# A change to a kernel

A Trainium2 kernel in Tile for eight cores. Each change is traced through the code before it is run; then its result is given, and at the end why.

## The inputs

From the reference program:

~~~python
D_MODEL = 1024
BATCH = 1
SEQ = 256
DEPTH = 2
MEM_LEN = 256
EPS = 1e-6
D_FF = 2816
CONV_WIDTH = 3
CONV_CH = D_MODEL // 2
SWA_HEADS = 8
SWA_KV_HEADS = 2
SWA_HEAD_DIM = 64
WINDOW = 128
MOBA_HEADS = 8
MOBA_KV_HEADS = 4
MOBA_HEAD_DIM = D_MODEL // MOBA_HEADS
MOBA_BLOCK = 256
MOBA_TOPK = 3
MOBA_Q_CHUNK = 16
REL_BUCKETS = 32
REL_MAX_DIST = 128
REL_HEADS = SWA_HEADS
XA_HEADS = 4
XA_HEAD_DIM = 128
XA_W = XA_HEADS * XA_HEAD_DIM
N_EVEN = (DEPTH + 1) // 2
N_ODD = DEPTH // 2
SWA_Q_W = SWA_HEADS * SWA_HEAD_DIM
SWA_KV_W = SWA_KV_HEADS * SWA_HEAD_DIM
EVEN_IN = 3 * CONV_CH + SWA_Q_W + 2 * SWA_KV_W
EVEN_MIX = CONV_CH + SWA_Q_W
MOBA_Q_W = MOBA_HEADS * MOBA_HEAD_DIM
MOBA_KV_W = MOBA_KV_HEADS * MOBA_HEAD_DIM
ODD_IN = MOBA_Q_W + 2 * MOBA_KV_W
kernel_name = 'hybrid_shortconv_swa_moba_macaron'
_drawn_inputs = setup_float32
def setup_float32(seed: int = 0) -> dict:
    key = jax.random.key(0)
    ks = jax.random.split(key, 32)
    f32 = jnp.float32
    def w(k, shape, fan_in):
        return jax.random.normal(k, shape, f32) * fan_in ** -0.5
    def gain(k, shape):
        return 1.0 + 0.02 * jax.random.normal(k, shape, f32)
    return {
        'x': jax.random.normal(ks[0], (BATCH, SEQ, D_MODEL), f32),
        'mem': jax.random.normal(ks[1], (BATCH, MEM_LEN, D_MODEL), f32),
        'ffn1_norm': gain(ks[2], (DEPTH, D_MODEL)),
        'ffn1_w_gate': w(ks[3], (DEPTH, D_MODEL, D_FF), D_MODEL),
        'ffn1_w_up': w(ks[4], (DEPTH, D_MODEL, D_FF), D_MODEL),
        'ffn1_w_down': w(ks[5], (DEPTH, D_FF, D_MODEL), D_FF),
        'mix_norm': gain(ks[6], (DEPTH, D_MODEL)),
        'ev_w_in': w(ks[7], (N_EVEN, D_MODEL, EVEN_IN), D_MODEL),
        'ev_conv_w': w(ks[8], (N_EVEN, CONV_WIDTH, CONV_CH), CONV_WIDTH),
        'ev_sinks': 0.5 * jax.random.normal(ks[9], (N_EVEN, SWA_HEADS), f32),
        'ev_w_out': w(ks[10], (N_EVEN, EVEN_MIX, D_MODEL), EVEN_MIX),
        'od_w_in': w(ks[11], (N_ODD, D_MODEL, ODD_IN), D_MODEL),
        'od_w_out': w(ks[12], (N_ODD, MOBA_Q_W, D_MODEL), MOBA_Q_W),
        'rel_bias': 0.2 * jax.random.normal(ks[13], (REL_BUCKETS, REL_HEADS), f32),
        'xa_norm': gain(ks[14], (DEPTH, D_MODEL)),
        'xa_w_q': w(ks[15], (DEPTH, D_MODEL, XA_W), D_MODEL),
        'xa_w_kv': w(ks[16], (DEPTH, D_MODEL, 2 * XA_W), D_MODEL),
        'xa_w_o': w(ks[17], (DEPTH, XA_W, D_MODEL), XA_W),
        'mem_norm': gain(ks[18], (D_MODEL,)),
        'ffn2_norm': gain(ks[19], (DEPTH, D_MODEL)),
        'ffn2_w_gate': w(ks[20], (DEPTH, D_MODEL, D_FF), D_MODEL),
        'ffn2_w_up': w(ks[21], (DEPTH, D_MODEL, D_FF), D_MODEL),
        'ffn2_w_down': w(ks[22], (DEPTH, D_FF, D_MODEL), D_FF),
        'final_norm': gain(ks[23], (D_MODEL,)),
    }
def setup_float32(seed=0):
    import zlib
    import numpy as np
    out = dict(_drawn_inputs(seed))
    spreads = {}
    factors = {'ffn1_norm': 4.157,
     'ev_sinks': 5.402,
     'xa_norm': 8.0,
     'mem_norm': 8.0,
     'ffn2_norm': 6.158,
     'final_norm': 2.901}
    for name, (base, spread) in spreads.items():
        noise = np.random.default_rng([zlib.crc32(name.encode()), seed]).standard_normal(out[name].shape)
        drawn = base * np.exp(spread * noise) if base else spread * noise
        out[name] = __import__('jax').numpy.asarray(drawn.astype(out[name].dtype))
    for name, factor in factors.items():
        out[name] = (out[name] * factor).astype(out[name].dtype)
    return out
def setup_inputs():
    return {k: jnp.asarray(v).astype(jnp.bfloat16) for k, v in setup_float32(0).items()}
~~~

## The kernel

This version passes the check below.

~~~python
import math
import ml_dtypes
import numpy as np
import concourse.bass as bass
from concourse import mybir
DT = mybir.dt.bfloat16
F32 = mybir.dt.float32
HF = mybir.dt.float16
ALU = mybir.AluOpType
ACTF = mybir.ActivationFunctionType
BF = ml_dtypes.bfloat16
ORDER = ""
LOG = []
FILL = 1.0
EIGHT = ("core_a", "core_b", "hbm")
GROUPS = [list(range(8))]
D, FF, KD, TOK, NG = 1024, 352, 8, 16, 2
FC = ((0, 128), (128, 128), (256, 96))
EPS = 1e-6
NEG = -1e30
def input_shard_spec():
    return {
        "ffn1_w_gate": (None, None, EIGHT),
        "ffn1_w_up": (None, None, EIGHT),
        "ffn1_w_down": (None, EIGHT, None),
        "ffn2_w_gate": (None, None, EIGHT),
        "ffn2_w_up": (None, None, EIGHT),
        "ffn2_w_down": (None, EIGHT, None),
        "ev_conv_w": (None, None, EIGHT),
        "ev_sinks": (None, EIGHT),
        "rel_bias": (None, EIGHT),
        "xa_w_kv": (None, None, EIGHT),
        "od_w_out": (None, EIGHT, None),
    }
def _rel_bucket(n):
    n = max(n, 0)
    if n < 16:
        return n
    big = 16 + int(np.float32(np.log(np.float32(n) / np.float32(16))) / np.float32(math.log(8.0)) * np.float32(16))
    return min(big, 31)
def _consts():
    ident = np.eye(128, dtype=np.float32)
    onehot = np.zeros((32, 384), np.float32)
    for col in range(384):
        onehot[_rel_bucket(255 - col), col] = 1.0
    dist = np.arange(128)[:, None] + 128 - np.arange(256)[None, :]
    swa = np.where((dist >= 0) & (dist < 128), 0.0, NEG).astype(np.float32)
    causal = np.where(dist >= 0, 0.0, NEG).astype(np.float32)
    masks = np.concatenate([swa, causal], axis=1).astype(BF)
    return ident.astype(BF), masks, onehot.astype(BF)
def kernel(tc, ins, outs):
    nc = tc.nc
    out = outs[0]
    PE, V, A, P, SP = nc.tensor, nc.vector, nc.scalar, nc.gpsimd, nc.sync
    pid = nc.sync.partition_id()
    ident_np, masks_np, onehot_np = _consts()
    ident_d = nc.inline_tensor(ident_np, name="ident_consts")
    masks_d = nc.inline_tensor(masks_np, name="mask_consts")
    onehot_d = nc.inline_tensor(onehot_np, name="onehot_consts")
    A.preload_act_table_set("natural_log_exp_and_others")
    from contextlib import ExitStack
    ctx = ExitStack()
    wp = ctx.enter_context(tc.sbuf_pool(name="weights", bufs=1))
    cp = ctx.enter_context(tc.sbuf_pool(name="consts", bufs=1))
    wk = ctx.enter_context(tc.sbuf_pool(name="work", bufs=1))
    ps_g = ctx.enter_context(tc.psum_pool(name="ps_g", bufs=1))
    ps_dn = ctx.enter_context(tc.psum_pool(name="ps_dn", bufs=1))
    def bank(which, g, shape, dtype=F32):
        return ps_g.tile(shape, dtype, name=f"b{which}{g}", tag=f"b{which}{g}")
    def work(g, name, shape, dtype=F32):
        return wk.tile(shape, dtype, name=name, tag=f"{name}{g}")
    identt = cp.tile([128, 128], DT, name="identt")
    ident = identt[:]
    masks = cp.tile([128, 512], DT, name="masks")
    mask_s, mask_c = masks[:, 0:256], masks[:, 256:512]
    dram = ctx.enter_context(tc.tile_pool(name="dram", bufs=1, space=bass.MemoryType.DRAM))
    bias_d = dram.tile([128, 384], DT, name="bias_d")
    onehot = cp.tile([32, 384], DT, name="onehot")
    table = cp.tile([32, 1], DT, name="table")
    ones = cp.tile([128, 128], DT, name="ones")
    xmin = cp.tile([64, D], DT, name="xmin")
    xin, min_ = xmin[0:32, :], xmin[32:64, :]
    gstage = cp.tile([83, 128], DT, name="gstage")
    gains = cp.tile([128, 83], F32, name="gains")
    sink_bf = cp.tile([128, 1], DT, name="sink_bf")
    sink = cp.tile([128, 1], F32, name="sink")
    nsink = cp.tile([128, 1], F32, name="nsink")
    xres = [cp.tile([128, KD, TOK], F32, name=f"xres{g}") for g in range(NG)]
    bias_s = cp.tile([128, 256], F32, name="bias_s")
    bias_c = cp.tile([128, 256], F32, name="bias_c")
    wg, wu, wd = {}, {}, {}
    for f in range(4):
        wg[f] = wp.tile([128, KD, FF], DT, name=f"wg{f}", tag=f"wg{f % 2}")
        wu[f] = wp.tile([128, KD, FF], DT, name=f"wu{f}", tag=f"wu{f % 2}")
        wd[f] = wp.tile([128, 3, D], DT, name=f"wd{f}", tag=f"wd{f % 2}")
    ev_in = wp.tile([128, KD, 384], DT, name="ev_in")
    od_in = wp.tile([128, KD, 384], DT, name="od_in")
    w_out = [wp.tile([128, D], DT, name=f"w_out{l}") for l in range(2)]
    xq = [wp.tile([128, KD, 512], DT, name=f"xq{l}", tag="xq") for l in range(2)]
    xo = [wp.tile([128, 4, D], DT, name=f"xo{l}", tag="xo") for l in range(2)]
    wkv = [wp.tile([128, KD, 128], DT, name=f"wkv{l}", tag="wkv") for l in range(2)]
    cb = ctx.enter_context(tc.sbuf_pool(name="coll", bufs=1))
    ag_all = [cb.tile([128, 8, 2, KD, TOK], HF, name=f"ag{g}") for g in range(NG)]
    ag = [t[:, 0:4].rearrange("p a j k t -> p (a j) k t") for t in ag_all]
    fin = [t[:, 4:8].rearrange("p a j k t -> p (a j k t)").bitcast(DT) for t in ag_all]
    rcv_f = [cb.tile([128, D], F32, name=f"rcvf{g}") for g in range(NG)]
    mem_ag = cb.tile([128, 8, 2, KD, 32], HF, name="mem_ag")
    kv_ag = [cb.tile([128, 8, 2 - l, 256], HF, name=f"kv_ag{l}") for l in range(2)]
    vx = [cb.tile([128, 2, 4, 128], HF, name=f"vx{l}") for l in range(2)]
    def kp(ap):
        return ap.rearrange("(k p) c -> p k c", p=128)
    def load_gu(f):
        n = "ffn1" if f % 2 == 0 else "ffn2"
        l = f // 2
        r = []
        for t, s in ((wg[f], ins[n + "_w_gate"]), (wu[f], ins[n + "_w_up"])):
            for h in range(2):
                r.append(lambda t=t, s=s, h=h: SP.dma_start(
                    out=t[:, 4 * h:4 * h + 4, :], in_=kp(s[l, 512 * h:512 * h + 512, :])))
        return [(0.36, d) for d in (r[0], r[2], r[1], r[3])]
    def load_d(f):
        n = "ffn1" if f % 2 == 0 else "ffn2"
        s = ins[n + "_w_down"]
        l = f // 2
        return [
            (0.52, lambda: SP.dma_start(out=wd[f][:, 0:2, :], in_=kp(s[l, 0:256, :]))),
            (0.2, lambda: SP.dma_start(out=wd[f][0:96, 2, :], in_=s[l, 256:352, :])),
        ]
    def dyn(dst, lo, src, start, width):
        return width / 512, lambda: SP.dma_start(out=dst[:, :, lo:lo + width], in_=kp(src[0, :, bass.ds(start, width)]))
    kv4 = (pid // 4) * 64
    kv2 = (pid // 2) * 128
    evw, odw = ins["ev_w_in"], ins["od_w_in"]
    load_ev = [dyn(ev_in, 64 * j, evw, pid * 64 + 512 * j, 64) for j in (2, 3)]
    load_ev += [dyn(ev_in, 256 + 64 * j, evw, kv4 + 2048 + 128 * j, 64) for j in range(2)]
    load_ev += [dyn(ev_in, 64 * j, evw, pid * 64 + 512 * j, 64) for j in (0, 1)]
    load_od = [dyn(od_in, 0, odw, pid * 128, 128)]
    load_od += [dyn(od_in, 128 + 128 * j, odw, kv2 + 1024 + 512 * j, 128) for j in range(2)]
    evo, odo = ins["ev_w_out"], ins["od_w_out"]
    load_evo = [
        (0.13, lambda q=q: SP.dma_start(out=w_out[0][64 * q:64 * q + 64, :], in_=evo[0, bass.ds(pid * 64 + 512 * q, 64), :]))
        for q in range(2)
    ]
    load_odo = [(0.26, lambda: SP.dma_start(out=w_out[1][:], in_=odo[0]))]
    def rows(dst, src, n):
        return [
            (n * src.shape[1] / 4096, lambda k=k: SP.dma_start(out=dst[:, k:k + n, :], in_=kp(src[128 * k:128 * k + 128 * n, :])))
            for k in range(0, src.shape[0] // 128, n)
        ]
    def load_xq(l):
        return rows(xq[l], ins["xa_w_q"][l], 4)
    def load_xo(l):
        return rows(xo[l], ins["xa_w_o"][l], 2)
    def load_kv(l):
        return rows(wkv[l], ins["xa_w_kv"][l], 8)
    queue = load_d(0) + [(0.13, lambda: SP.dma_start(out=masks[:], in_=masks_d[:, :]))] + load_kv(0) + load_ev + load_evo + load_xq(0) + load_xo(0)
    queue += load_gu(1) + load_d(1)
    queue += load_kv(1) + load_gu(2) + load_d(2) + load_od + load_odo + load_xq(1) + load_xo(1)
    queue += load_gu(3) + load_d(3)
    def after(d, first):
        tc.add_manual_dep(
            d.ins, first.ins.name,
            mybir.DependencyInfo(mybir.DependencyClass.Sync, mybir.DependencyReason.DATA),
            reason="pace weight loads")
    def issue(first, mb=0.75):
        while queue and mb > 0:
            size, start = queue.pop(0)
            after(start(), first)
            mb -= size
    V.memset(gstage[64:83, :], 0.0)
    for g in range(NG):
        SP.dma_start(out=xin[g * TOK:(g + 1) * TOK, :], in_=ins["x"][0, bass.ds(pid * TOK + g * 128, TOK), :])
    SP.dma_start(out=min_, in_=ins["mem"][0, bass.ds(pid * 32, 32), :])
    A.dma_start(out=identt[:], in_=ident_d[:, :])
    A.dma_start(out=gstage[0:16, :], in_=ins["ffn1_norm"][:, :].rearrange("l (k p) -> (l k) p", p=128))
    A.dma_start(out=gstage[64:72, :], in_=ins["mem_norm"][:].rearrange("(k p) -> k p", p=128))
    A.dma_start(out=gstage[16:32, :], in_=ins["mix_norm"][:, :].rearrange("l (k p) -> (l k) p", p=128))
    A.dma_start(out=gstage[32:48, :], in_=ins["xa_norm"][:, :].rearrange("l (k p) -> (l k) p", p=128))
    for h in range(2):
        for t, s in ((wg[0], ins["ffn1_w_gate"]), (wu[0], ins["ffn1_w_up"])):
            (SP.dma_start(out=t[:, 4 * h:4 * h + 4, :], in_=kp(s[0, 512 * h:512 * h + 512, :])))
    P.dma_start(out=gstage[48:64, :], in_=ins["ffn2_norm"][:, :].rearrange("l (k p) -> (l k) p", p=128))
    P.dma_start(out=gstage[72:80, :], in_=ins["final_norm"][:].rearrange("(k p) -> k p", p=128))
    P.dma_start(out=gstage[80:83, 0:64], in_=ins["ev_conv_w"][0])
    P.dma_start(out=table[:], in_=ins["rel_bias"][:, :])
    P.dma_start(out=onehot[:], in_=onehot_d[:, :])
    P.dma_start(out=sink_bf[:], in_=ins["ev_sinks"][0:1, 0:1].partition_broadcast(128))
    V.memset(ones[:], 1.0 / D)
    ident_h = cp.tile([128, 128], HF, name="ident_h")
    V.tensor_copy(out=ident_h[:], in_=ident)
    epst = cp.tile([128, 1], F32, name="epst")
    V.memset(epst[:], EPS)
    half = cp.tile([128, 128], HF, name="half")
    V.tensor_scalar(out=half[:], in0=ident, scalar1=0.5, scalar2=None, op0=ALU.mult)
    def gain(col):
        return gains[:, col * 8:col * 8 + 8]
    G_F1, G_MIX, G_XA, G_F2, G_MEM, G_FIN = (0, 1), (2, 3), (4, 5), (6, 7), 8, 9
    def split(src, dst, lo):
        V.tensor_copy(out=dst, in_=src)
        return V.tensor_tensor(out=lo, in0=src, in1=dst, op=ALU.subtract)
    def rmsnorm(g, gcol, dst, lo=None):
        x = xres[g]
        sq = work(g, "sq", [128, KD, TOK], DT)
        A.activation(sq[:], x[:], ACTF.Square)
        pss = bank("z", g, [128, TOK])
        for k in range(KD):
            PE.matmul(pss[:], ones[:], sq[:, k, :], start=(k == 0), stop=(k == KD - 1))
        xg = work(g, "xg", [128, KD, TOK])
        V.tensor_tensor(out=xg[:], in0=x[:], in1=gain(gcol).unsqueeze(2).to_broadcast([128, KD, TOK]), op=ALU.mult)
        yield 0.2, 1.0
        rstd = work(g, "rstd", [128, TOK])
        A.activation(rstd[:], pss[:], ACTF.Ln, bias=epst[:])
        A.activation(rstd[:], rstd[:], ACTF.Exp, scale=-0.5)
        rb = rstd[:].unsqueeze(1).to_broadcast([128, KD, TOK])
        if lo is None:
            return V.tensor_tensor(out=dst, in0=xg[:], in1=rb, op=ALU.mult)
        V.tensor_tensor(out=xg[:], in0=xg[:], in1=rb, op=ALU.mult)
        return split(xg[:], dst, lo)
    n_coll = NG * 13 + 3
    shared = [t[:] for t in (*ag_all, *rcv_f, mem_ag, *kv_ag)] + ag + fin
    shared += [t[:].rearrange("p (r f) -> p r f", r=8) for t in rcv_f]
    shared += [t[:, 0:512].bitcast(HF).rearrange("p (r f) -> p r f", r=8) for t in rcv_f]
    cc = ctx.enter_context(tc.collective(replica_groups=GROUPS, shared_outs=shared, sems=n_coll))
    sems = iter(cc.sems)
    n_sent = [0]
    def allgather(dst, src, pattern):
        s = next(sems)
        n_sent[0] += 1
        inc = cc.remote_dma_broadcast_einops(dst, src, remote_sem=s, repeat=pattern)
        cc.wait_inc(s, inc, acquire=[dst])
    def alltoall(dst, src, pattern, **sizes):
        s = next(sems)
        n_sent[0] += 1
        inc = cc.remote_dma_broadcast_einops(dst, src, remote_sem=s, rearrange=pattern, sizes=sizes or None)
        cc.wait_inc(s, inc, acquire=[dst])
    def gather_norm(g, gcol, mid=()):
        xn = work(g, "xn", [128, KD, TOK], HF)
        done = yield from rmsnorm(g, gcol, xn[:])
        allgather(ag[g], xn[:], "R p k t -> S p R k t")
        issue(done)
        yield 0.0, 2.8
        yield from mid
    lock = [None]
    def reduce_out(g, groups, weight, fine=False, mid=()):
        while lock[0] is not None:
            yield None
        lock[0] = g
        pd = ps_dn.tile([128, 2, 4, 128], F32, name="pd", tag="pd")
        part = work(g, "partf" if fine else "part", [128, 8, KD, TOK], F32 if fine else HF)
        n_groups = len(groups)
        for gi, terms in enumerate(groups):
            last = gi == n_groups - 1
            if gi:
                yield 0.9, 0.9
            for k in range(KD):
                for ti, (lhs, rhs) in enumerate(terms):
                    PE.matmul(pd[:, k // 4, k % 4, :], lhs(k), rhs,
                              start=(k % 4 == 0 and gi == 0 and ti == 0),
                              stop=(k % 4 == 3 and last and ti == len(terms) - 1))
                if last and k % 4 == 3:
                    n = k // 4
                    o = part[:, :, 4 * n:4 * n + 4, :].rearrange("p s k t -> p k s t")
                    i = pd[:, n].rearrange("p k (s t) -> p k s t", t=TOK)
                    done = V.tensor_copy(out=o, in_=i) if n else A.activation(o, i, ACTF.Copy)
        lock[0] = None
        rc = rcv_f[g][:] if fine else rcv_f[g][:, 0:512].bitcast(HF)
        rc = rc.rearrange("p (r f) -> p r f", r=8)
        alltoall(rc, part[:].rearrange("p s k t -> p s (k t)"), "R p S f -> S p R f")
        issue(done)
        yield 0.45, 3.0
        yield from mid
        if fine:
            sm = work(g, "sg", [128, KD * TOK])
            V.tensor_reduce(out=sm[:], in_=rc.rearrange("p r f -> p f r"), axis=mybir.AxisListType.X, op=ALU.add)
            xv = xres[g][:].rearrange("p k t -> p (k t)")
            V.scalar_tensor_tensor(out=xv, in0=sm[:], scalar=0.5, in1=xv, op0=ALU.mult, op1=ALU.add)
        else:
            pr = bank("z", g, [128, KD, TOK])
            for r in range(8):
                PE.matmul(pr[:], weight, rc[:, r, :], start=(r == 0), stop=(r == 7))
            V.tensor_tensor(out=xres[g][:], in0=xres[g][:], in1=pr[:], op=ALU.add)
        yield 0.45, 0.9
    def ffn(f, g, mid=()):
        fine = f == 0
        acts = [ag_all[g][:, :, j] for j in range(2)] if fine else [ag[g]]
        na = len(acts)
        h = work(g, "h", [128, 3, 128], HF)
        hl = work(g, "hl", [128, 3, 128], HF) if fine else None
        gc = work(g, "gc", [128, 3, 128])
        sg = work(g, "sg", [128, 3, 128])
        def proj(which, w, cl, ch):
            ps = bank(which, g, [128, ch - cl, 128])
            for c in range(cl, ch):
                lo, cs = FC[c]
                for ai, act in enumerate(acts):
                    for k in range(KD):
                        PE.matmul(ps[0:cs, c - cl, :], w[:, k, lo:lo + cs], act[:, :, k, :],
                                  start=(k == 0 and ai == 0), stop=(k == KD - 1 and ai == na - 1))
            return ps
        def gate(pg, sl):
            V.tensor_scalar(out=gc[sl], in0=pg[sl[0]], scalar1=-40.0, scalar2=None, op0=ALU.max)
            A.activation(sg[sl], gc[sl], ACTF.Exp, scale=-1.0)
            A.activation(sg[sl], sg[sl], ACTF.Ln, bias=1.0)
            A.activation(sg[sl], sg[sl], ACTF.Exp, scale=-1.0)
        def up(pu, sl):
            V.tensor_tensor(out=gc[sl], in0=gc[sl], in1=pu[sl[0]], op=ALU.mult)
        def hidden(sl):
            if fine:
                V.tensor_tensor(out=sg[sl], in0=gc[sl], in1=sg[sl], op=ALU.mult)
                split(sg[sl], h[sl], hl[sl])
            else:
                V.tensor_tensor(out=h[sl], in0=gc[sl], in1=sg[sl], op=ALU.mult)
        s0, s1 = (slice(0, 128), slice(0, 2)), (slice(0, 96), slice(2, 3))
        gate(proj("x", wg[f], 0, 2), s0)
        yield 0.9 * na, 0.9 * na, 1
        up(proj("y", wu[f], 0, 2), s0)
        yield 0.9 * na, 0.9 * na, 1
        gate(proj("x", wg[f], 2, 3), s1)
        yield 0.45 * na, 0.45 * na, 1
        hidden(s0)
        up(proj("y", wu[f], 2, 3), s1)
        yield 0.45 * na, 0.9 * na
        hidden(s1)
        def terms(c):
            cs = FC[c][1]
            return [(lambda k: wd[f][0:cs, c, 128 * k:128 * k + 128], hh[0:cs, c, :]) for hh in [h, hl][:na]]
        yield from reduce_out(g, [terms(0) + terms(1), terms(2)], half[:], fine, mid)
    kt = [cp.tile([128, 256], HF, name=f"kt{l}") for l in range(2)]
    vt = [cp.tile([128, 2, 128], HF, name=f"vt{l}") for l in range(2)]
    vcv = cp.tile([64, 2 + 256], HF, name="vcv")
    V.memset(vcv[:, 0:2], 0.0)
    nl_t = [cp.tile([128, 257], F32, name=f"nl{g}") for g in range(NG)]
    zeros = cp.tile([128, 256], DT, name="zeros")
    V.memset(zeros[:], 0.0)
    cdiag = cp.tile([64, 3, 64], HF, name="cdiag")
    def softmax_pv(l, g, qT, ktile, vtile, lo, bias, scale, sunk, y, banks):
        dh = 128 - lo
        nk = g + 1
        c0 = 256 - 128 * nk
        nl = nl_t[g]
        pl = bank(banks[0], g, [128, 256])
        PE.matmul(pl[:, c0:256], qT[lo:128, :], ktile[lo:128, 0:128 * nk], start=True, stop=True)
        nm = work(g, "nm", [128, 1])
        V.tensor_tensor_reduce(
            out=nl[:, c0:256], in0=pl[:, c0:256], in1=bias[:, c0:256], scale=-scale,
            scalar=nsink[:] if sunk else 1e30, op0=ALU.add, op1=ALU.min, accum_out=nm[:])
        p = work(g, "p", [128, 257], HF)
        den = work(g, "den", [128, 1])
        c1 = 257 if sunk else 256
        A.activation(p[:, c0:c1], nl[:, c0:c1], ACTF.Exp, bias=nm[:], scale=-1.0, accum_out=den[:])
        yield 0.2, 0.8
        r = work(g, "r", [128, 1])
        V.reciprocal(r[:], den[:])
        dg = work(g, "dg", [128, 128], HF)
        V.tensor_scalar(out=dg[:], in0=ident, scalar1=r[:], scalar2=None, op0=ALU.mult)
        yield 0.0, 0.8
        pt_ps = bank(banks[1], g, [128, 2, 128])
        for j in range(nk):
            PE.matmul(pt_ps[:, j, :], p[:, c0 + 128 * j:c0 + 128 * j + 128], dg[:], start=True, stop=True)
        pt = work(g, "pt", [128, 2, 128], HF)
        A.activation(pt[:, 0:nk, :], pt_ps[:, 0:nk, :], ACTF.Copy)
        yield 0.1, 0.7
        po = bank(banks[2], g, [128, 128])
        for j in range(nk):
            PE.matmul(po[lo:128, :], vtile[:, j, 0:dh], pt[:, j, :], start=(j == 0), stop=(j == nk - 1))
        return A.activation(y[lo:128, :], po[lo:128, :], ACTF.Copy)
    def transpose_v(l, g, vs, lo, which):
        pt = bank(which, g, [128, 128], HF)
        PE.transpose(pt[:, 0:128 - lo], vs[lo:128, :], ident_h[lo:128, lo:128])
        V.tensor_copy(out=vt[l][:, g, 0:128 - lo], in_=pt[:, 0:128 - lo])
    def even_mix(g):
        act = ag[g]
        qT = work(g, "qT", [128, 128], HF)
        y = work(g, "y", [128, 128], HF)
        vs = work(g, "vs", [128, 128], HF)
        cb_ = work(g, "cb", [64, 2, 128])
        def proj(which, lo):
            ps = bank(which, g, [128, 128])
            for k in range(KD):
                PE.matmul(ps[:], ev_in[:, k, lo:lo + 128], act[:, :, k, :], start=(k == 0), stop=(k == KD - 1))
            return ps
        pu = proj("x", 128)
        A.activation(qT[64:128, :], pu[64:128, :], ACTF.Copy)
        pk = proj("y", 256)
        V.tensor_copy(out=kt[0][64:128, 128 * g:128 * g + 128], in_=pk[0:64, :])
        A.activation(vs[64:128, :], pk[64:128, :], ACTF.Copy)
        yield 0.9, 0.9
        pb = proj("z", 0)
        sm = softmax_pv(0, g, qT, kt[0], vt[0], 64, bias_s, 0.125, True, y, "yyz")
        A.activation(cb_[:, 0, :], pb[64:128, :], ACTF.Copy)
        step = next(sm)
        A.activation(cb_[:, 1, :], pb[0:64, :], ACTF.Copy)
        yield 0.65, 1.3
        c0 = 2 + 128 * g
        V.tensor_tensor(out=vcv[:, c0:c0 + 128], in0=pu[0:64, :], in1=cb_[:, 0, :], op=ALU.mult)
        transpose_v(0, g, vs, 64, "z")
        yield next(sm)
        pc = bank("x", g, [64, 128])
        for j in range(3):
            PE.matmul(pc[:], cdiag[:, j, :], vcv[:, c0 - 2 + j:c0 + 126 + j], start=(j == 0), stop=(j == 2))
        yield next(sm)
        V.tensor_tensor(out=y[0:64, :], in0=pc[:], in1=cb_[:, 1, :], op=ALU.mult)
        done = yield from sm
        return y, done
    def odd_mix(g):
        act = ag[g]
        qT = work(g, "qT", [128, 128], HF)
        y = work(g, "y", [128, 128], HF)
        vs = work(g, "vs", [128, 128], HF)
        def proj(which, j):
            ps = bank(which, g, [128, 128])
            for k in range(KD):
                PE.matmul(ps[:], od_in[:, k, 128 * j:128 * j + 128], act[:, :, k, :], start=(k == 0), stop=(k == KD - 1))
            return ps
        A.activation(qT[:], proj("x", 0)[:], ACTF.Copy)
        V.tensor_copy(out=kt[1][:, 128 * g:128 * g + 128], in_=proj("y", 1)[:])
        yield 0.9, 0.9
        A.activation(vs[:], proj("z", 2)[:], ACTF.Copy)
        sm = softmax_pv(1, g, qT, kt[1], vt[1], 0, bias_c, 128 ** -0.5, False, y, "xzy")
        yield next(sm)
        transpose_v(1, g, vs, 0, "y")
        done = yield from sm
        return y, done
    def mixer(l, g):
        y, done = yield from (even_mix(g) if l == 0 else odd_mix(g))
        yield 0.1, 0.4
        yield from reduce_out(g, [[(lambda k: w_out[l][:, 128 * k:128 * k + 128], y[:])]], ident_h[:])
    qx = [cp.tile([128, 2, 4, 32], HF, name=f"qx{g}") for g in range(NG)]
    for g in range(NG):
        V.memset(qx[g][:], 0.0)
    def xattn(l, g):
        fine = l == 0
        xn = work(g, "xnx", [128, 2, KD, TOK], HF)
        yield from rmsnorm(g, G_XA[l], xn[:, 0], xn[:, 1] if fine else None)
        yield 0.0, 1.4 if fine else 0.9
        pq = bank("x", g, [128, 4, TOK])
        na = 2 if fine else 1
        for h in range(4):
            for ai in range(na):
                for k in range(KD):
                    PE.matmul(pq[:, h, :], xq[l][:, k, 128 * h:128 * h + 128], xn[:, ai, k, :],
                              start=(k == 0 and ai == 0), stop=(k == KD - 1 and ai == na - 1))
        V.tensor_copy(out=qx[g][:, 0, :, 0:TOK], in_=pq[:])
        terms = [(0, 0)]
        if fine:
            V.tensor_tensor(out=qx[g][:, 1, :, 0:TOK], in0=pq[:], in1=qx[g][:, 0, :, 0:TOK], op=ALU.subtract)
            terms = [(0, 0), (0, 1), (1, 0)]
        yield 0.8 * na, 0.8 * na + 0.4
        pl = bank("y", g, [128, 256])
        for ti, (qi, ki) in enumerate(terms):
            for h in range(4):
                PE.matmul(pl[32 * h:32 * h + 32, :], qx[g][:, qi, h, :], kv_ag[l][:, h, ki, :],
                          start=(ti == 0), stop=(ti == len(terms) - 1))
        sc = 128 ** -0.5
        nm = work(g, "nm", [128, 1])
        V.tensor_tensor_reduce(out=nl_t[g][:, 0:256], in0=pl[:], in1=zeros[:], scale=-sc, scalar=1e30,
                               op0=ALU.add, op1=ALU.min, accum_out=nm[:])
        p = work(g, "p", [128, 257], HF)
        den = work(g, "den", [128, 1])
        A.activation(p[:, 0:256], nl_t[g][:, 0:256], ACTF.Exp, bias=nm[:], scale=-1.0, accum_out=den[:])
        r = work(g, "r", [128, 1])
        V.reciprocal(r[:], den[:])
        dg = work(g, "dg", [128, 128], HF)
        V.tensor_scalar(out=dg[:], in0=ident, scalar1=r[:], scalar2=None, op0=ALU.mult)
        yield 0.3, 2.2
        pt_ps = bank("z", g, [128, 2, 4, 32])
        for j in range(2):
            PE.matmul(pt_ps[:, j, :, :], p[:, 128 * j:128 * j + 128], dg[:], start=True, stop=True)
        pt = work(g, "ptx", [128, 2, 4, TOK], HF)
        A.activation(pt[:], pt_ps[:, :, :, 0:TOK], ACTF.Copy)
        yield 0.1, 0.6
        po = bank("x", g, [128, 4, TOK])
        for h in range(4):
            for j in range(2):
                PE.matmul(po[:, h, :], vx[l][:, j, h, :], pt[:, j, h, :], start=(j == 0), stop=(j == 1))
        ox = work(g, "ox", [128, 4, TOK], HF)
        V.tensor_copy(out=ox[:], in_=po[:])
        yield 0.2, 0.6
        pr = bank("y", g, [128, KD, TOK])
        for k in range(KD):
            for h in range(4):
                PE.matmul(pr[:, k, :], xo[l][:, h, 128 * k:128 * k + 128], ox[:, h, :], start=(h == 0), stop=(h == 3))
        V.tensor_tensor(out=xres[g][:], in0=xres[g][:], in1=pr[:], op=ALU.add)
        yield 0.8, 1.3
    def finish(g):
        xn = work(g, "xn", [128, KD, TOK], HF)
        yield from rmsnorm(g, G_FIN, xn[:])
        yield 0.0, 0.9
        pt = bank("x", g, [TOK, KD, 128], HF)
        for k in range(KD):
            PE.transpose(pt[:, k, :], xn[:, k, :], ident_h[:])
        o = work(g, "o", [TOK, KD, 128], DT)
        A.activation(o[:, 0:4], pt[:, 0:4], ACTF.Copy)
        V.tensor_copy(out=o[:, 4:8], in_=pt[:, 4:8])
        allgather(fin[g], o[:].rearrange("t k p -> t (k p)"), "R t f -> S (R t) f")
        SP.dma_start(out=out[0, 128 * g:128 * g + 128, :], in_=fin[g])
        yield 0.3, 1.0
    def fill(us):
        if lock[0] is None:
            warm = ps_dn.tile([128, 2, 512], F32, name="pd", tag="pd")
            for _ in range(int(us / 0.11)):
                PE.matmul(warm[:, 0, 0:256], ones[:], zeros[:], start=True, stop=True)
    ET = mybir.EngineType
    order = ctx.enter_context(tc.manual_schedule(engines={ET.PE, ET.DVE, ET.Activation, ET.Pool}))
    stat = cp.tile([64, 2], F32, name="stat")
    dgf = cp.tile([64, 32], F32, name="dgf")
    dgh = cp.tile([64, 2, 32], DT, name="dgh")
    xn0 = cp.tile([128, NG, 2, KD, TOK], HF, name="xn0")
    memn = cp.tile([128, 2, KD, 32], HF, name="memn")
    def stats(r):
        sqx = work(0, "partf", [128, 8, KD, TOK])[r].rearrange("p s k t -> p (s k t)")
        A.activation(sqx, xmin[r, :], ACTF.Square, accum_out=stat[r, 0:1])
        A.activation(stat[r, 1:2], stat[r, 0:1], ACTF.Ln, bias=epst[r, :], scale=1.0 / D)
        A.activation(stat[r, 1:2], stat[r, 1:2], ACTF.Exp, scale=-0.5)
        V.tensor_scalar(out=dgf[r, :], in0=ident[r, r], scalar1=stat[r, 1:2], scalar2=None, op0=ALU.mult)
        split(dgf[r, :], dgh[r, 0, :], dgh[r, 1, :])
    def normed(r, g):
        pn = bank("x", g, [128, KD, 32])
        for k in range(KD):
            for j in range(2):
                PE.matmul(pn[:, k, :], xmin[r, 128 * k:128 * k + 128], dgh[r, j, :], start=(j == 0), stop=(j == 1))
        return pn
    def scaled(pn, gcol, lo, n, dst, dst_lo):
        xg = work(0 if lo else 1, "xg" if n == TOK else "xg32_", [128, KD, n])
        V.tensor_tensor(out=xg[:], in0=pn[:, :, lo:lo + n], in1=gain(gcol).unsqueeze(2).to_broadcast([128, KD, n]), op=ALU.mult)
        return split(xg[:], dst, dst_lo)
    rx, rm = slice(0, 32), slice(32, 64)
    fill(3.0)
    stats(rx)
    pgt = bank("y", 0, [128, 83], DT)
    PE.transpose(pgt[:], gstage[:], ident[0:83, 0:83])
    V.tensor_copy(out=gains[:], in_=pgt[:])
    ptx = bank("y", 1, [128, KD, 32], DT)
    for k in range(KD):
        PE.transpose(ptx[:, k, :], xin[:, 128 * k:128 * k + 128], ident[0:32, 0:32])
    pn = normed(rx, 0)
    for g in range(NG):
        done = scaled(pn, G_F1[0], g * TOK, TOK, xn0[:, g, 0], xn0[:, g, 1])
        allgather(ag_all[g][:], xn0[:, g], "R p j k t -> S p R j k t")
    issue(done)
    stats(rm)
    fill(1.0)
    pn = normed(rm, 1)
    for g in range(NG):
        V.tensor_copy(out=xres[g][:], in_=ptx[:, :, g * TOK:(g + 1) * TOK])
    done = scaled(pn, G_MEM, 0, 32, memn[:, 0], memn[:, 1])
    allgather(mem_ag[:], memn[:], "R p a k t -> S p R a k t")
    issue(done)
    def bias_tables():
        V.tensor_copy(out=sink[:], in_=sink_bf[:])
        V.tensor_scalar(out=nsink[:], in0=sink_bf[:], scalar1=-1.0, scalar2=None, op0=ALU.mult)
        for g in range(NG):
            V.tensor_copy(out=nl_t[g][:, 256:257], in_=nsink[:])
        for j in range(3):
            V.tensor_scalar(out=cdiag[:, j, :], in0=ident[0:64, 0:64], scalar1=gains[0:64, 80 + j:81 + j], scalar2=None, op0=ALU.mult)
        tb = cp.tile([32, 128], DT, name="tb")
        V.tensor_copy(out=tb[:], in_=table[:].to_broadcast([32, 128]))
        pb = bank("z", 1, [128, 384])
        PE.matmul(pb[:], tb[:], onehot[:], start=True, stop=True)
        bt = cp.tile([128, 384], DT, name="bt")
        A.activation(bt[:], pb[:], ACTF.Copy)
        A.dma_start(out=bias_d[:], in_=bt[:])
    bsk = cp.tile([128, 256], DT, name="bsk")
    def bias_load():
        skew = bias_d[:].rearrange("p c -> (p c)")[127:127 + 128 * 383].rearrange("(p c) -> p c", c=383)[:, 0:256]
        SP.dma_start(out=bsk[:], in_=skew)
    def bias_finish():
        V.scalar_tensor_tensor(out=bias_s[:], in0=bsk[:], scalar=8.0, in1=mask_s, op0=ALU.mult, op1=ALU.add)
        V.scalar_tensor_tensor(out=bias_c[:], in0=bsk[:], scalar=128 ** 0.5, in1=mask_c, op0=ALU.mult, op1=ALU.add)
    def mem_kv(l):
        na = 2 - l
        while lock[0] is not None:
            yield None
        pk = ps_dn.tile([128, 2, 256], F32, name="pd", tag="pd")[:, 0]
        for ai in range(na):
            for k in range(KD):
                PE.matmul(pk, wkv[l][:, k, :], mem_ag[:, :, ai, k, :],
                          start=(k == 0 and ai == 0), stop=(k == KD - 1 and ai == na - 1))
        kvs = wk.tile([128, na, 256], HF, name="kvs", tag=f"kvs{l}")
        done = A.activation(kvs[:, 0, :], pk, ACTF.Copy)
        if na == 2:
            done = V.tensor_tensor(out=kvs[:, 1, :], in0=pk, in1=kvs[:, 0, :], op=ALU.subtract)
        allgather(kv_ag[l][:], kvs[:], "R p a m -> S p R a m")
        issue(done)
        yield 0.9 * na, 0.9 * na + 3.5
    def mem_v(l):
        while lock[0] is not None:
            yield None
        pt = ps_dn.tile([128, 2, 1024], HF, name="pd", tag="pd")
        for j in range(2):
            pj = pt[:, j, 0:512].rearrange("p (h d) -> p h d", h=4)
            for h in range(4):
                PE.transpose(pj[:, h, :], kv_ag[l][:, 4 + h, 0, 128 * j:128 * j + 128], ident_h[:])
            V.tensor_copy(out=vx[l][:, j], in_=pj)
        yield 0.4, 1.0
    def mem_start():
        bias_finish()
        yield from mem_kv(0)
    def group(g):
        mid = [mem_start(), mem_v(0), mem_kv(1), mem_v(1)] if g == 1 else [()] * 4
        for l in range(2):
            yield from ffn(2 * l, g, mid[0] if l == 0 else ())
            yield from gather_norm(g, G_MIX[l], mid[1] if l == 0 else ())
            yield from mixer(l, g)
            yield from xattn(l, g)
            yield from gather_norm(g, G_F2[l])
            yield from ffn(2 * l + 1, g, mid[2] if l == 0 else ())
            if l == 0:
                yield from gather_norm(g, G_F1[1], mid[3])
        yield from finish(g)
    bias_tables()
    bias_load()
    fill(1.5)
    runs = {"a": group(0), "b": group(1)}
    ready = {"a": 0.0, "b": 5.5}
    pe_free, who = 0.0, "a"
    order = iter(ORDER)
    while runs:
        who = next(order, None) or min(runs, key=lambda n: (ready[n], n))
        if who not in runs:
            continue
        before = ready[who]
        first, c0 = nc.next_id(), n_sent[0]
        try:
            step = next(runs[who])
        except StopIteration:
            del runs[who]
            continue
        if step is None:
            ready[who] = max(before, pe_free) + 0.3
            continue
        busy, latency = step[:2]
        LOG.append((who, first, nc.next_id(), c0, n_sent[0], len(step) > 2))
        t = max(before, pe_free) if busy else before
        if busy:
            pe_free = t + busy
        ready[who] = t + latency
    issue(done, 1000.0)
    ctx.close()
~~~

## The check

Each version is built for the chip and then run in the instruction-level simulator with its race detector on. The run must end, and the outputs must be finite and agree with the reference within bounds. A version can fail by a data race, a semaphore race, a deadlock, NaN or inf, wrong values, a read of memory that it has not written, or a refusal by the build. The simulator fills memory that was never written with NaN and refuses most reads of bytes that still belong to an earlier tile. Tile gives a tile its slot at its first write; tiles of one tag take their slots in the order in which the code first writes them, while other ready work may be reordered; a deadlock over slots is found when the kernel is built.

## Change 1, to the kernel above

~~~diff
--- before.py
+++ after.py
@@ -11,7 +11,8 @@
 BF = ml_dtypes.bfloat16
 ORDER = ""
 LOG = []
-FILL = 1.0
+FILL = 0.6
+MB = 0.45
 EIGHT = ("core_a", "core_b", "hbm")
 GROUPS = [list(range(8))]
 D, FF, KD, TOK, NG = 1024, 352, 8, 16, 2
@@ -153,20 +154,29 @@
         return rows(xo[l], ins["xa_w_o"][l], 2)
     def load_kv(l):
         return rows(wkv[l], ins["xa_w_kv"][l], 8)
-    queue = load_d(0) + [(0.13, lambda: SP.dma_start(out=masks[:], in_=masks_d[:, :]))] + load_kv(0) + load_ev + load_evo + load_xq(0) + load_xo(0)
-    queue += load_gu(1) + load_d(1)
-    queue += load_kv(1) + load_gu(2) + load_d(2) + load_od + load_odo + load_xq(1) + load_xo(1)
-    queue += load_gu(3) + load_d(3)
+    queue = []
+    for key, loads in (
+        ("d0", load_d(0)), ("masks", [(0.13, lambda: SP.dma_start(out=masks[:], in_=masks_d[:, :]))]),
+        ("kv0", load_kv(0)), ("in0", load_ev), ("out0", load_evo), ("q0", load_xq(0)), ("o0", load_xo(0)),
+        ("f1", load_gu(1) + load_d(1)), ("kv1", load_kv(1)), ("f2", load_gu(2) + load_d(2)),
+        ("in1", load_od), ("out1", load_odo), ("q1", load_xq(1)), ("o1", load_xo(1)), ("f3", load_gu(3) + load_d(3)),
+    ):
+        queue += [(key, *ld) for ld in loads]
     def after(d, first):
         tc.add_manual_dep(
             d.ins, first.ins.name,
             mybir.DependencyInfo(mybir.DependencyClass.Sync, mybir.DependencyReason.DATA),
             reason="pace weight loads")
-    def issue(first, mb=0.75):
+    def issue(first, mb=MB):
         while queue and mb > 0:
-            size, start = queue.pop(0)
+            _, size, start = queue.pop(0)
             after(start(), first)
             mb -= size
+        latest[0] = first
+    latest = [None]
+    def need(key):
+        while any(q[0] == key for q in queue):
+            issue(latest[0], 0.01)
     V.memset(gstage[64:83, :], 0.0)
     for g in range(NG):
         SP.dma_start(out=xin[g * TOK:(g + 1) * TOK, :], in_=ins["x"][0, bass.ds(pid * TOK + g * 128, TOK), :])
@@ -207,7 +217,7 @@
             PE.matmul(pss[:], ones[:], sq[:, k, :], start=(k == 0), stop=(k == KD - 1))
         xg = work(g, "xg", [128, KD, TOK])
         V.tensor_tensor(out=xg[:], in0=x[:], in1=gain(gcol).unsqueeze(2).to_broadcast([128, KD, TOK]), op=ALU.mult)
-        yield 0.2, 1.0
+        yield 0.4, 0.8
         rstd = work(g, "rstd", [128, TOK])
         A.activation(rstd[:], pss[:], ACTF.Ln, bias=epst[:])
         A.activation(rstd[:], rstd[:], ACTF.Exp, scale=-0.5)
@@ -238,7 +248,7 @@
         done = yield from rmsnorm(g, gcol, xn[:])
         allgather(ag[g], xn[:], "R p k t -> S p R k t")
         issue(done)
-        yield 0.0, 2.8
+        yield 0.0, 2.4, "x"
         yield from mid
     lock = [None]
     def reduce_out(g, groups, weight, fine=False, mid=()):
@@ -267,7 +277,7 @@
         rc = rc.rearrange("p (r f) -> p r f", r=8)
         alltoall(rc, part[:].rearrange("p s k t -> p s (k t)"), "R p S f -> S p R f")
         issue(done)
-        yield 0.45, 3.0
+        yield 0.45, 2.7, "z"
         yield from mid
         if fine:
             sm = work(g, "sg", [128, KD * TOK])
@@ -310,6 +320,7 @@
                 split(sg[sl], h[sl], hl[sl])
             else:
                 V.tensor_tensor(out=h[sl], in0=gc[sl], in1=sg[sl], op=ALU.mult)
+        need(f"f{f}" if f else "d0")
         s0, s1 = (slice(0, 128), slice(0, 2)), (slice(0, 96), slice(2, 3))
         gate(proj("x", wg[f], 0, 2), s0)
         yield 0.9 * na, 0.9 * na, 1
@@ -353,7 +364,7 @@
         V.reciprocal(r[:], den[:])
         dg = work(g, "dg", [128, 128], HF)
         V.tensor_scalar(out=dg[:], in0=ident, scalar1=r[:], scalar2=None, op0=ALU.mult)
-        yield 0.0, 0.8
+        yield 0.0, 0.8, banks[1]
         pt_ps = bank(banks[1], g, [128, 2, 128])
         for j in range(nk):
             PE.matmul(pt_ps[:, j, :], p[:, c0 + 128 * j:c0 + 128 * j + 128], dg[:], start=True, stop=True)
@@ -422,6 +433,7 @@
         done = yield from sm
         return y, done
     def mixer(l, g):
+        need(f"out{l}")
         y, done = yield from (even_mix(g) if l == 0 else odd_mix(g))
         yield 0.1, 0.4
         yield from reduce_out(g, [[(lambda k: w_out[l][:, 128 * k:128 * k + 128], y[:])]], ident_h[:])
@@ -430,6 +442,7 @@
         V.memset(qx[g][:], 0.0)
     def xattn(l, g):
         fine = l == 0
+        need(f"o{l}")
         xn = work(g, "xnx", [128, 2, KD, TOK], HF)
         yield from rmsnorm(g, G_XA[l], xn[:, 0], xn[:, 1] if fine else None)
         yield 0.0, 1.4 if fine else 0.9
@@ -462,7 +475,7 @@
         V.reciprocal(r[:], den[:])
         dg = work(g, "dg", [128, 128], HF)
         V.tensor_scalar(out=dg[:], in0=ident, scalar1=r[:], scalar2=None, op0=ALU.mult)
-        yield 0.3, 2.2
+        yield 0.3, 1.8, "z"
         pt_ps = bank("z", g, [128, 2, 4, 32])
         for j in range(2):
             PE.matmul(pt_ps[:, j, :, :], p[:, 128 * j:128 * j + 128], dg[:], start=True, stop=True)
@@ -495,11 +508,11 @@
         allgather(fin[g], o[:].rearrange("t k p -> t (k p)"), "R t f -> S (R t) f")
         SP.dma_start(out=out[0, 128 * g:128 * g + 128, :], in_=fin[g])
         yield 0.3, 1.0
-    def fill(us):
-        if lock[0] is None:
-            warm = ps_dn.tile([128, 2, 512], F32, name="pd", tag="pd")
+    def fill(us, which="x", g=0):
+        if us >= 0.11:
+            warm = bank(which, g, [128, 256])
             for _ in range(int(us / 0.11)):
-                PE.matmul(warm[:, 0, 0:256], ones[:], zeros[:], start=True, stop=True)
+                PE.matmul(warm[:], ones[:], zeros[:], start=True, stop=True)
     ET = mybir.EngineType
     order = ctx.enter_context(tc.manual_schedule(engines={ET.PE, ET.DVE, ET.Activation, ET.Pool}))
     stat = cp.tile([64, 2], F32, name="stat")
@@ -568,6 +581,7 @@
         V.scalar_tensor_tensor(out=bias_s[:], in0=bsk[:], scalar=8.0, in1=mask_s, op0=ALU.mult, op1=ALU.add)
         V.scalar_tensor_tensor(out=bias_c[:], in0=bsk[:], scalar=128 ** 0.5, in1=mask_c, op0=ALU.mult, op1=ALU.add)
     def mem_kv(l):
+        need(f"kv{l}")
         na = 2 - l
         while lock[0] is not None:
             yield None
@@ -594,6 +608,7 @@
             V.tensor_copy(out=vx[l][:, j], in_=pj)
         yield 0.4, 1.0
     def mem_start():
+        need("masks")
         bias_finish()
         yield from mem_kv(0)
     def group(g):
@@ -615,11 +630,14 @@
     ready = {"a": 0.0, "b": 5.5}
     pe_free, who = 0.0, "a"
     order = iter(ORDER)
+    wait_bank = {"a": None, "b": None}
     while runs:
         who = next(order, None) or min(runs, key=lambda n: (ready[n], n))
         if who not in runs:
             continue
         before = ready[who]
+        if wait_bank[who] and before - pe_free > 0.3:
+            fill(FILL * (before - pe_free), wait_bank[who], "ab".index(who))
         first, c0 = nc.next_id(), n_sent[0]
         try:
             step = next(runs[who])
@@ -630,7 +648,8 @@
             ready[who] = max(before, pe_free) + 0.3
             continue
         busy, latency = step[:2]
-        LOG.append((who, first, nc.next_id(), c0, n_sent[0], len(step) > 2))
+        wait_bank[who] = step[2] if len(step) > 2 and isinstance(step[2], str) else None
+        LOG.append((who, first, nc.next_id(), c0, n_sent[0], len(step) > 2 and step[2] == 1, before, max(before, pe_free) + latency, latency))
         t = max(before, pe_free) if busy else before
         if busy:
             pe_free = t + busy
~~~

### Trace

1. The hunks in order.
 - Constants: `FILL` 1.0 to 0.6, new `MB = 0.45`.
 - Load queue: entries become `(key, size, start)`. `issue` pops three fields, defaults to `MB` and records `latest[0]`. `need(key)` is new.
 - `rmsnorm`: yields 0.4, 0.8.
 - `gather_norm`, `reduce_out`, `softmax_pv`, `xattn`: one yield each gains a bank letter ("x", "z", `banks[1]`, "z"), some with new times.
 - `need` calls in `ffn`, `mixer`, `xattn`, `mem_kv`, `mem_start`.
 - `fill`: writes `bank(which, g, [128, 256])`, tag `b{which}{g}`, not `pd`.
 - Main loop: `wait_bank`, a `fill` before a step, a longer `LOG` tuple.

2. Queue contents. The key list runs d0, masks, kv0, in0, out0, q0, o0, f1, kv1, f2, in1, out1, q1, o1, f3. The old sums gave the same order, and `(key, *ld)` has three fields, matching `_, size, start`. No load is lost.

3. Is `latest` usable when `need` first runs? It is assigned after `issue` is defined but before any call. The first call is `issue(done)` after the xn0 allgathers, so `latest[0]` is a vector instruction before `ffn(0, ...)` reaches `need("d0")`. Each `issue(latest[0], 0.01)` pops one entry, since every size exceeds 0.01; the loop ends when the key is gone. Not None, and finite.

4. Slower pacing raises the question whether a weight is read before its load is traced. Readers:
 - wd[0]: `need("d0")` at the top of `ffn(0)`. wg[0] and wu[0] are loaded outside the queue.
 - masks: `need("masks")` precedes `bias_finish()`.
 - wkv[l]: `need(f"kv{l}")` precedes the first matmul.
 - ev_in, w_out[0]: `need("out0")` in `mixer` precedes `even_mix`, and in0 is ahead of out0. For l=1, in1 is ahead of out1, so od_in is covered.
 - xq, xo: `need(f"o{l}")`, with q ahead of o.
 - wg, wu, wd 1 to 3: `need(f"f{f}")`, each key holding both gate/up and down.
 Every reader has its write traced first, so Tile sees the read after the write.

5. Can a load now come so early that its slot wait closes a cycle? wg2 takes wg0's slot, wg3 takes wg1's; xq, xo and wkv have one slot each. Sizes before kv1: 0.72 + 0.13 + 0.25 + 0.75 + 0.26 + 1.0 + 1.0 + 2.16 = 6.27; f2 begins at 6.52, xq1 at about 9.69. Paced `issue` calls bring at least 0.45 each, less than before. `need` jumps to 6.27 when a enters `ffn(1)`, which is only fresh wg1 slots. The wg2 jump happens at `ffn(2, a)`, long after b, 5.5 behind with some extra middle work, has traced `ffn(0)`. xq1 is forced at `xattn(1, a)`, a whole ffn, gather, ffn, gather and mixer after a's `ffn(1)` began; b's `xattn(0)` is traced well before that on these times. f3 is forced at `ffn(3, a)`, after b's `ffn(1)`. An early load waits for PE readers whose own weights stand earlier in the queue, and closes no cycle as long as its own readers are written behind those on PE. The manual dependency points from an older instruction, so it adds no backward edge. No cycle is visible.

6. `fill` legality. `warm` is 256 F32, 1 KiB in a 2 KiB bank; operands are `ones` [128,128] and `zeros` [128,256], both bf16 and both memset before the first fill. Output is fp32 in PSUM with start and stop set. Nobody reads `warm`. The name of the tag already exists for x, y, z and g 0, 1, so PSUM stays at 6 + 2 banks.

7. Does a fill land on a bank whose present tile still has a later reader? With one slot per tag and fixed PE order, that could be a deadlock: it is one if the reader waits for work behind the fill. The letters:
 - `gather_norm` "x": the previous x tile is either the last `proj("x", ...)` of ffn, read by `gate`, or `po` of xattn, read into `ox`. Both reads are traced already.
 - `reduce_out` "z": earlier z tiles are `pss` (read by Ln), even `po` (copied into `y`), odd `pt_ps` (copied into `pt`). `pr` comes after the fill.
 - `softmax_pv` even: `banks[1]` is "y" of "yyz". The pending step comes through `yield next(sm)`; `pl` in y was consumed by the tensor_tensor_reduce. The next code uses x for `pc`, then y for `pt_ps`. The conv's `pu` in x is untouched.
 - Odd: `banks[1]` is "z" of "xzy"; `proj("z", 2)` was copied to `vs`. `transpose_v` uses y.
 - `xattn` "z": `pss` was read by Ln.
 Each closes on its reader standing earlier in program order.

8. Stale `wait_bank`. On a `None` step the loop continues before `wait_bank` is updated, so a second fill may follow. `None` after a lettered yield arises only in `mid` waits (`mem_kv`, `mem_v`), which use `pd`; x or z of that group is still free. Every other step rewrites the value. The ffn yields carry integer 1, which `isinstance(..., str)` turns into None.

9. Start-up fills. `fill(3.0)` on x0 precedes `normed(rx, 0)`. `fill(1.0)` on x0 comes after both `scaled(pn, ...)` reads of x0. `fill(1.5)` comes before any ffn step. The former lock guard protected `pd`, which fill no longer writes, so its removal takes nothing away.

10. Accumulation bits. The Trainium skill's page on PSUM states that a first matmul clears the whole bank's bits over its quadrants. No accumulation is open across a lettered yield in that bank: `pd`, the one group kept open over a yield, lies in `ps_dn`. Two engines on one bank are kept apart by the slot release.

11. Altered interleaving and remote buffers. Can another core overwrite `ag[g]` or `rcv_f[g]` before it is read? Within a group, each allgather into `ag[g]` is followed by an alltoall that depends on reading `ag[g]`, and the next allgather needs that alltoall from all ranks. The new yield times change only the merging of a and b and the fills, identically on every core, and each collective takes its own semaphore. The count is unchanged.

12. Weighing. The riskiest new access is the fill in a working bank, closed by the earlier reader traced in step 7; next is just-in-time loading, closed by the `need` calls of step 4. The residual doubt is how SP ordering meets slot waits under the new order. The forecast is a pass.

Verdict before the run: it passes the check (chance of passing: 87 in 100).

### Result

The version passed the check.

## Why change 1 passed

A near version read memory that it had not written, or went out of bounds:

~~~text
concourse.bass_interp.WorkerFailure: Worker process crashed during simulation: 1 (exit code 1), 2 (exit code 1), 3 (exit code 1), 4 (exit code 1), 5 (exit code 1), 6 (exit code 1), 7 (exit code 1), 8 (exit code 1)
Worker 1 raised RuntimeError: Attempt to read data for sbuf tensor wd1_135 (id: 26) accessed memory that's uninitialized
(The other workers' errors are in this exception's `raised`, and on stderr.)
~~~

From that version to this one (the hunks that bear on the fault; 5 others are left out):

~~~diff
--- before.py
+++ after.py
@@ -155,8 +155,12 @@
     def load_kv(l):
         return rows(wkv[l], ins["xa_w_kv"][l], 8)
-    queue = load_d(0) + [(0.13, lambda: SP.dma_start(out=masks[:], in_=masks_d[:, :]))] + load_kv(0) + load_ev + load_evo + load_xq(0) + load_xo(0)
-    queue += load_gu(1) + load_d(1)
-    queue += load_kv(1) + load_gu(2) + load_d(2) + load_od + load_odo + load_xq(1) + load_xo(1)
-    queue += load_gu(3) + load_d(3)
+    queue = []
+    for key, loads in (
+        ("d0", load_d(0)), ("masks", [(0.13, lambda: SP.dma_start(out=masks[:], in_=masks_d[:, :]))]),
+        ("kv0", load_kv(0)), ("in0", load_ev), ("out0", load_evo), ("q0", load_xq(0)), ("o0", load_xo(0)),
+        ("f1", load_gu(1) + load_d(1)), ("kv1", load_kv(1)), ("f2", load_gu(2) + load_d(2)),
+        ("in1", load_od), ("out1", load_odo), ("q1", load_xq(1)), ("o1", load_xo(1)), ("f3", load_gu(3) + load_d(3)),
+    ):
+        queue += [(key, *ld) for ld in loads]
     def after(d, first):
         tc.add_manual_dep(
@@ -166,7 +170,12 @@
     def issue(first, mb=MB):
         while queue and mb > 0:
-            size, start = queue.pop(0)
+            _, size, start = queue.pop(0)
             after(start(), first)
             mb -= size
+        latest[0] = first
+    latest = [None]
+    def need(key):
+        while any(q[0] == key for q in queue):
+            issue(latest[0], 0.01)
     V.memset(gstage[64:83, :], 0.0)
     for g in range(NG):
@@ -312,4 +321,5 @@
             else:
                 V.tensor_tensor(out=h[sl], in0=gc[sl], in1=sg[sl], op=ALU.mult)
+        need(f"f{f}" if f else "d0")
         s0, s1 = (slice(0, 128), slice(0, 2)), (slice(0, 96), slice(2, 3))
         gate(proj("x", wg[f], 0, 2), s0)
~~~

The easiest break was a weight read whose load had not yet been traced. `MB = 0.45` shrinks each paced batch, and a read written before its load has no write to wait for.

Counting the printed queue entries at 0.45 per `issue`, the twelfth call is the one that brings the last `wd1` piece (`wd[f][0:96, 2, :]`), and the eleventh brings its first. Group a reads `wd[1]` in `reduce_out` after 2 start-up calls and 4 of its own. Group b and its `mid` work can add at most about 5 if it is level with a, and it trails. In the near version nothing else pulled the queue. Its printed hunks show `mb=MB` but not the value; at 0.45 its message, a read of `wd1_135` that is "uninitialized", fits that count.

Here `need(f"f{f}" if f else "d0")` at the top of `ffn` pops until no entry of that key remains. All of `load_gu(1) + load_d(1)` is therefore traced before the first projection, and Tile orders the reads behind it. The kernel before the change was protected by `mb=0.75`: its seventh call finishes `f1`.

The rule is from the code and the message: a load must be traced before its reader. The bank-letter fills stay safe because the previous tile's reader is always traced before them.

On a chip. No chip run of this version is shown, and a pass in the simulator leaves that open.

The trace in hindsight. Step 4 decided it: every queued weight has a `need` before its first reader, and it named `need(f"f{f}")` as holding both gate/up and down. That is the hole the near version fell into. The recounted sums (6.27, 6.52, about 9.69) agree with the printed sizes. No step's conclusion is false, but step 7's list of z tiles is incomplete: before the `reduce_out` fill of `ffn(0)` no `pss` has been written, and group b's z bank last held `pb` of `bias_tables`, whose copy into `bt` is already traced. Step 5 rested partly on a guess about how a and b interleave "on these times"; the pass settles its doubt about SP order against slot waits, which step 12 left open, for the build and the simulator only.

To carry over. When paced weight loads are made smaller, count the calls traced before each first read and check that something, such as a `need` on that weight's key, forces the remaining loads ahead of the reader.
